# A change to a kernel

A Trainium2 kernel in Tile. Each change is traced through the code before it is run; then its result is given, and at the end why.

## The inputs

From the reference program:

~~~python
D_MODEL = 1024
BATCH = 1
SEQ = 1024
DEPTH = 1
DEC_BATCH = 1
DEC_SEQ = 64
PAST_LEN = 128
CHUNK = 64
EPS = 1e-6
ROPE_THETA = 10000.0
N_HEADS_A = 8
N_KV_A = 2
GROUP_A = N_HEADS_A // N_KV_A
HD_A = 64
D_ATT_A = N_HEADS_A * HD_A
D_KV_A = N_KV_A * HD_A
N_IDX_HEADS = 8
D_IDX = 32
D_QIDX = N_IDX_HEADS * D_IDX
IDX_SCALE = (N_IDX_HEADS * D_IDX) ** -0.5
TOPK_MAX = 256
Q_BLOCK = 128
POOL_WINDOWS = (2, 4, 8, 16)
N_POOL_GROUPS = 4
POOL_GROUP = 128
D_POOL = N_POOL_GROUPS * POOL_GROUP
POOL_HIST = 15
N_MEM = 256
N_HEADS_M = 4
HD_M = 128
D_MEM_ATT = N_HEADS_M * HD_M
N_BRANCH = 3
D_FF = -(-(8 * D_MODEL) // (3 * 256)) * 256
IN_WIDTHS = (D_ATT_A, D_KV_A, D_KV_A, D_QIDX, D_IDX, N_IDX_HEADS, D_POOL, D_MEM_ATT, N_BRANCH * D_MODEL)
D_IN = D_ATT_A + 2 * D_KV_A + D_QIDX + D_IDX + N_IDX_HEADS + D_POOL + D_MEM_ATT + N_BRANCH * D_MODEL
kernel_name = 'hybrid_dsa_pool_memory_streaming_step'
_drawn_inputs = setup_inputs
def setup_inputs(seed: int = 0) -> dict:
    key = jax.random.key(seed)
    ks = jax.random.split(key, 32)
    f32 = jnp.float32
    L = DEPTH
    def nrm(k, shape, scale):
        return jax.random.normal(k, shape, f32) * scale
    def gain(k, shape):
        return 1.0 + 0.1 * jax.random.normal(k, shape, f32)
    return {
        'x_prompt': nrm(ks[0], (BATCH, SEQ, D_MODEL), 1.0),
        'x_sample': nrm(ks[1], (DEC_BATCH, DEC_SEQ, D_MODEL), 1.0),
        'mem_prompt': nrm(ks[2], (BATCH, N_MEM, D_MODEL), 1.0),
        'cache_a_k': nrm(ks[3], (L, DEC_BATCH, PAST_LEN, N_KV_A, HD_A), 1.0),
        'cache_a_v': nrm(ks[4], (L, DEC_BATCH, PAST_LEN, N_KV_A, HD_A), 1.0),
        'cache_idx_k': nrm(ks[5], (L, DEC_BATCH, PAST_LEN, D_IDX), 1.0),
        'cache_pool': nrm(ks[6], (L, DEC_BATCH, POOL_HIST, D_POOL), 1.0),
        'cache_mem_k': nrm(ks[7], (L, DEC_BATCH, N_MEM, N_HEADS_M, HD_M), 1.0),
        'cache_mem_v': nrm(ks[8], (L, DEC_BATCH, N_MEM, N_HEADS_M, HD_M), 1.0),
        'g_mix': gain(ks[9], (L, D_MODEL)),
        'w_in': nrm(ks[10], (L, D_MODEL, D_IN), D_MODEL ** -0.5),
        'g_qa': gain(ks[11], (L, HD_A)),
        'g_ka': gain(ks[12], (L, HD_A)),
        'g_kidx': gain(ks[13], (L, D_IDX)),
        'g_qm': gain(ks[14], (L, HD_M)),
        'g_mem': gain(ks[15], (L, D_MODEL)),
        'w_mem_kv': nrm(ks[16], (L, D_MODEL, 2 * D_MEM_ATT), D_MODEL ** -0.5),
        'g_km': gain(ks[17], (L, HD_M)),
        'w_pool': nrm(ks[18], (L, N_POOL_GROUPS, POOL_GROUP, POOL_GROUP), POOL_GROUP ** -0.5),
        's_pool': gain(ks[19], (L, D_POOL)),
        'w_oa': nrm(ks[20], (L, D_ATT_A, D_MODEL), D_ATT_A ** -0.5),
        'w_ob': nrm(ks[21], (L, D_POOL, D_MODEL), D_POOL ** -0.5),
        'w_om': nrm(ks[22], (L, D_MEM_ATT, D_MODEL), D_MEM_ATT ** -0.5),
        'w_out': nrm(ks[23], (L, D_MODEL, D_MODEL), D_MODEL ** -0.5),
        'g_ffn': gain(ks[24], (L, D_MODEL)),
        'w_gate': nrm(ks[25], (L, D_MODEL, D_FF), D_MODEL ** -0.5),
        'w_up': nrm(ks[26], (L, D_MODEL, D_FF), D_MODEL ** -0.5),
        'w_down': nrm(ks[27], (L, D_FF, D_MODEL), D_FF ** -0.5),
    }
def setup_inputs(seed=0):
    import zlib
    import numpy as np
    out = dict(_drawn_inputs(seed))
    spreads = {}
    factors = {'g_qa': 4.926, 'g_qm': 8.0}
    for name, (base, spread) in spreads.items():
        noise = np.random.default_rng([zlib.crc32(name.encode()), seed]).standard_normal(out[name].shape)
        drawn = base * np.exp(spread * noise) if base else spread * noise
        out[name] = jnp.asarray(drawn.astype(out[name].dtype))
    for name, factor in factors.items():
        out[name] = (out[name] * factor).astype(out[name].dtype)
    return out
~~~

## The kernel

This version passes the check below. Parts that the changes do not touch are left out, as marked.

~~~python
from contextlib import ExitStack
import concourse.bass as bass
import concourse.tile as tile
from concourse import mybir
from concourse._compat import with_exitstack
from concourse.masks import make_identity
F32 = mybir.dt.float32
F32R = mybir.dt.float32r
AF = mybir.ActivationFunctionType
OP = mybir.AluOpType
AX = mybir.AxisListType
PSUM = bass.MemoryType.PSUM
DRAM = bass.MemoryType.DRAM
D = 1024
KT = D // 128
SEQ = 1024
DEC = 64
PAST = 128
T = SEQ + DEC
NB = 9
TS = [(b * 128, min(128, T - b * 128)) for b in range(NB)]
CH = [(0, 364), (364, 362), (726, 362)]
OCH = [(0, 384), (384, 384), (768, 320)]
SETS = [(0, 512), (512, 576)]
ACH = [(0, 256), (256, 256), (512, 288), (800, 288)]
EPS = 1e-6
HA, HDA = 8, 64
HI, DI = 8, 32
IDX_SCALE = (HI * DI) ** -0.5
NF = 2816 // 128
NP = NF // 2
NEG = -1e30
FPT, FSG = 3, 2
ACT_SEL = (3, 5, 7)
DVE_SEL = (8, 2, 4, 6)
INADM = -3.0e38
F16 = mybir.dt.float16
I32 = mybir.dt.int32
WINDOWS = (2, 4, 8, 16)
@with_exitstack
def encoder_step(ctx: ExitStack, tc: tile.TileContext, a: dict, o: list):
    nc = tc.nc
    V, A, G, PE, SP = nc.vector, nc.scalar, nc.gpsimd, nc.tensor, nc.sync
    const = ctx.enter_context(tc.tile_pool(name="const", bufs=1))
    wp = ctx.enter_context(tc.tile_pool(name="wp", bufs=1))
    wl = ctx.enter_context(tc.tile_pool(name="wl", bufs=1))
    dram = ctx.enter_context(tc.tile_pool(name="dram", bufs=1, space=DRAM))
    ps1_c = tc.tile_pool(name="ps1", bufs=1, space=PSUM)
# ... lines 49 to 51 left out
    ident = const.tile([128, 128], F32, name="ident")
    make_identity(nc, ident)
    ident_r = const.tile([128, 128], F32R, name="ident_r")
    V.tensor_copy(ident_r, ident)
    mone = const.tile([128, 1], F32, name="mone")
    V.memset(mone, -1.0)
    mhalf = const.tile([128, 8], F32, name="mhalf")
    V.memset(mhalf, -0.5)
    def bcast_row(dst, src, off, n):
        SP.dma_start(dst, bass.AP(tensor=src.tensor, offset=src.offset + off, ap=[[0, 128], [1, n]]))
    def col(name, src, n):
        t = const.tile([128, n], F32, name=name)
        SP.dma_start(t, src.rearrange("(c p) -> p c", p=128))
        return t
    def mm(dt=F32):
        return psum[0].tile([128, 512], dt, name="mm", tag="mm", bufs=n_mm[0])
    n_tr = [2]
    def tr(dt=F32):
        return psum[0].tile([128, 1024], dt, name="tr", tag="tr", bufs=n_tr[0])
    def lo_of(lo, src, hi):
        V.tensor_tensor(lo, src, hi.bitcast(F32), op=OP.subtract)
    turn = [0]
    third = [0]
    def round_hi(hi, src):
        turn[0] += 1
        if third[0] and (turn[0] % 2 or third[0] > 1):
            A.copy(hi, src)
        else:
            G.tensor_scalar(hi, src, 1.0, 1.0, op0=OP.mult, op1=OP.mult)
    def split_tiles():
        return [wl.tile([128, 1024], F32R, name=nm, tag=nm, bufs=2) for nm in ("whi", "wlo")]
    def wblock(src, shape, raw=None, hl_=None):
        n = 1
        for s in shape:
            n *= s
        letters = "abc"[:len(shape)]
        pat = f"p ({' '.join(letters)}) -> p {' '.join(letters)}"
        kw = {l: s for l, s in zip(letters, shape)}
        raw = (raw_tile() if raw is None else raw)[:, :n]
        hi, lo = [t[:, :n] for t in (hl_ or split_tiles())]
        SP.dma_start(raw.rearrange(pat, **kw), src)
        round_hi(hi, raw)
        lo_of(lo, raw, hi)
        return hi.rearrange(pat, **kw), lo.rearrange(pat, **kw)
    def matmul3(ps, pairs):
        n = len(pairs) * 3
        i = 0
        for lh, ll, rh, rl in pairs:
            for l, r in ((lh, rh), (lh, rl), (ll, rh)):
                PE.matmul(ps, l, r, start=i == 0, stop=i == n - 1)
                i += 1
    def rstd(r, ss, inv):
        G.tensor_scalar(r, ss, inv, EPS, op0=OP.mult, op1=OP.add)
        G.tensor_tensor(r, r, mhalf[:r.shape[0], :r.shape[1]], op=OP.pow)
    def transpose_split(src, n, hi, lo):
        for g in range(0, KT, 4):
            ps = mm()
            for k in range(4):
                PE.transpose(ps[:, k * 128:k * 128 + n], src[:n, (g + k) * 128:(g + k + 1) * 128], ident[:n, :n])
            pv = ps.rearrange("p (k t) -> p k t", t=128)[:, :, :n]
            A.copy(hi[:, g:g + 4], pv)
            lo_of(lo[:, g:g + 4], pv, hi[:, g:g + 4])
    def row_norm(pool, xt, n, g):
        h = pool.tile([128, D], F32, name="h", tag="h", bufs=2)
        ss = pool.tile([128, 1], F32, name="ss", tag="ss", bufs=3)
        A.activation(h[:n], xt[:n], AF.Square, accum_out=ss[:n])
        r = pool.tile([128, 1], F32, name="rs", tag="rs", bufs=3)
        rstd(r[:n], ss[:n], 1.0 / D)
        V.scalar_tensor_tensor(h[:n], xt[:n], r[:n], g[:n], op0=OP.mult, op1=OP.mult)
        return h
    def rope(pool, out, src, n, heads, hd, C, S):
        half = hd // 2
        sz = heads * hd
        t1 = pool.tile([128, 288], F32, name="rope1", tag="rope1", bufs=1)[:n, :sz].rearrange("p (h d) -> p h d", h=heads)
        t2 = pool.tile([128, 288], F32, name="rope2", tag="rope2", bufs=1)[:n, :sz].rearrange("p (h d) -> p h d", h=heads)
        V.tensor_tensor(t1, src, C[:n, None, :].to_broadcast([n, heads, hd]), op=OP.mult)
        V.tensor_tensor(t2[:, :, :half], src[:, :, half:], S[:n, None, :half].to_broadcast([n, heads, half]), op=OP.mult)
        V.tensor_tensor(t2[:, :, half:], src[:, :, :half], S[:n, None, half:].to_broadcast([n, heads, half]), op=OP.mult)
        V.tensor_tensor(out, t1, t2, op=OP.add)
    def token_major(w, b, n_out):
        t0, n = TS[b]
        ps = mm()[:n, :n_out]
        matmul3(ps, [(hh[:, k, t0:t0 + n], hl[:, k, t0:t0 + n], w[0][:, k], w[1][:, k]) for k in range(KT)])
        return ps
    def tm_weights(pool, src, n, bufs=1):
        hi = pool.tile([128, KT, n], F32R, name="tmhi", tag="tmhi", bufs=bufs)
        lo = pool.tile([128, KT, n], F32R, name="tmlo", tag="tmlo", bufs=bufs)
        step = 1024 // n
        for k0 in range(0, KT, step):
            k1 = min(KT, k0 + step)
            raw = wp.tile([128, 1024], F32, name="raw", tag="raw", bufs=3)[:, :(k1 - k0) * n]
            raw = raw.rearrange("p (k j) -> p k j", j=n)
            SP.dma_start(raw, src[:, k0:k1])
            round_hi(hi[:, k0:k1], raw)
            lo_of(lo[:, k0:k1], raw, hi[:, k0:k1])
        return hi, lo
    def chunks_of(n):
        return [(0, n)] if n <= 512 else [(0, n // 2), (n // 2, n // 2)]
    def bank_view(ps, n):
        c = chunks_of(n)
        return ps.rearrange("p (c x) -> p c x", x=512)[:, :len(c), :c[0][1]]
    def as_view(t, n):
        return t.rearrange("p (c x) -> p c x", x=chunks_of(n)[0][1])
    side_m = dram.tile([KT, 2, 128, T], F32, name="side_m")
    side_a = dram.tile([KT, 2, 128, T], F32, name="side_a")
    gate_b = dram.tile([KT, 128, T], F32, name="gate_b")
    q_a = dram.tile([T, 512], F32, name="q_a")
    q_m = dram.tile([T, 512], F32, name="q_m")
    k_t = dram.tile([128, 2, 2, SEQ + PAST + DEC], F32, name="k_t")
    v_a = dram.tile([T, 128], F32, name="v_a")
    mem_k = dram.tile([256, 512], F32, name="mem_k")
    mem_v = dram.tile([256, 512], F32, name="mem_v")
    def xrows(b):
        return a["x_prompt"][b * 128:(b + 1) * 128] if b < 8 else a["x_sample"]
    def raw_tile():
        return wp.tile([128, 1024], F32, name="raw", tag="raw", bufs=3)
    def head_norm(pool, ps, n, heads, hd, out):
        junk = pool.tile([128, 128], F32, name="hjunk", tag="hjunk", bufs=1)
        ss = pool.tile([128, heads], F32, name="hss", tag="hss", bufs=2)
        for h in range(heads):
            A.activation(junk[:n, :hd], ps[:, h * hd:(h + 1) * hd], AF.Square, accum_out=ss[:n, h:h + 1])
        r = pool.tile([128, heads], F32, name="hr", tag="hr", bufs=2)
        rstd(r[:n], ss[:n], 1.0 / hd)
        pv = ps.rearrange("p (h d) -> p h d", h=heads)
        V.tensor_tensor(out, pv, r[:n, :, None].to_broadcast([n, heads, hd]), op=OP.mult)
    def gate_block(w, xh_, xl_, ps):
        matmul3(ps, [(w[0][:, k], w[1][:, k], xh_[:, k], xl_[:, k]) for k in range(KT)])
    sel_c = tc.tile_pool(name="sel", bufs=1, side="right")
    sel = sel_c.__enter__()
    nkey = [128 * (b + 1) for b in range(8)] + [PAST + DEC]
    score = [sel.tile([128, nkey[b]], F32, name=f"score{b}") for b in range(NB)]
    hpool_c = tc.tile_pool(name="hpool", bufs=1, side="right")
    fil = hpool = hpool_c.__enter__()
    hh = hpool.tile([128, KT, T], F32R, name="hh")
    hl = hpool.tile([128, KT, T], F32R, name="hl")
    def fraw():
        return fil.tile([128, 1024], F32, name="fraw", tag="fraw", bufs=1)
    def fgate(f):
        return wblock(a["w_gates"][f], (KT, 128), fraw())
    def fps(cn):
        return psum[0].tile([128, 512], F32, name="fl", tag="fl", bufs=n_fl[0])[:, :cn]
    def fsig(w, c0, cn):
        ps = fps(cn)
        gate_block(w, hh[:, :, c0:c0 + cn], hl[:, :, c0:c0 + cn], ps)
        sg = fil.tile([128, 384], F32, name="fsg", tag="fsg", bufs=FSG)[:, :cn]
        A.activation(sg, ps, AF.Tanh, scale=0.5)
        return sg
    first = []
    ip_c = tc.tile_pool(name="idx", bufs=1)
    ip = ip_c.__enter__()
    with tc.tile_pool(name="xphase", bufs=1) as xp:
        gmix = xp.tile([128, D], F32, name="gmix")
        for b in range(NB):
            t0, n = TS[b]
            xt = xp.tile([128, D], F32, name="xt", tag="xt", bufs=2) if b % 2 else raw_tile()
# ... lines 207 to 209 left out
            junk = xp.tile([128, D], F16, name="xjunk", tag="xjunk", bufs=1)
            ss = xp.tile([128, 1], F32, name="ss", tag="ss", bufs=3)
            A.activation(junk[:n], xt[:n], AF.Square, accum_out=ss[:n])
            r = xp.tile([128, 1], F32, name="rs", tag="rs", bufs=3)
            rstd(r[:n], ss[:n], 1.0 / D)
            V.scalar_tensor_tensor(xt[:n], xt[:n], r[:n], gmix[:n], op0=OP.mult, op1=OP.mult)
            transpose_split(xt, n, hh[:, :, t0:t0 + n], hl[:, :, t0:t0 + n])
            if b in (0, 2):
                first.append(fgate(8 + len(first)))
    gqm_c = col("gqm_c", a["g_qm"], 1)
    gffn_c = col("gffn_c", a["g_ffn"], 8)
    spool_c = col("spool_c", a["s_pool"], 4)
    V.tensor_scalar(spool_c, spool_c, 0.5, None, op0=OP.mult)
    if True:
        cosi = ip.tile([128, NB, DI], F32, name="cosi")
        sini = ip.tile([128, NB, DI], F32, name="sini")
        SP.dma_start(cosi, a["cos_i"].rearrange("(b p) d -> p b d", p=128))
        SP.dma_start(sini, a["sin_i"].rearrange("(b p) d -> p b d", p=128))
        gk = ip.tile([128, DI], F32, name="gk")
        bcast_row(gk, a["g_kidx"], 0, DI)
        w = tm_weights(ip, a["w_idx"], 296)
        kstack = ip.tile([128, SEQ + PAST + DEC], F32R, name="kstack")
        def stack_key(src, n, c0):
            k4 = ip.tile([128, 4, DI], F32R, name="k4", tag="k4", bufs=2)
            A.copy(k4[:n, 0:2], src[:, None, :].to_broadcast([n, 2, DI]))
            V.tensor_tensor(k4[:n, 2:4], src[:, None, :].to_broadcast([n, 2, DI]),
                            k4[:n, 0:2].bitcast(F32), op=OP.subtract)
            ps = mm(F32R)
            PE.transpose(ps[:, :n], k4[:n].rearrange("p s d -> p (s d)"), ident_r[:n, :n])
            A.copy(kstack[:, c0:c0 + n], ps[:, :n])
        ck = ip.tile([128, DI], F32, name="ck")
        SP.dma_start(ck, a["cache_idx_k"])
        stack_key(ck, 128, SEQ)
        def idx_proj(b):
            t0, n = TS[b]
            ps = token_major(w, b, 296)
            junk = ip.tile([128, DI], F32, name="junk", tag="junk", bufs=1)
            ss = ip.tile([128, 1], F32, name="ss", tag="ss", bufs=2)
            A.activation(junk[:n], ps[:, 256:288], AF.Square, accum_out=ss[:n])
            r = ip.tile([128, 1], F32, name="r", tag="r", bufs=2)
            rstd(r[:n], ss[:n], 1.0 / DI)
            qk = ip.tile([128, 9, DI], F32, name="qk", tag="qk", bufs=2)
            A.copy(qk[:n, :8].rearrange("p h d -> p (h d)"), ps[:, :256])
            V.scalar_tensor_tensor(qk[:n, 8], ps[:, 256:288], r[:n], gk[:n], op0=OP.mult, op1=OP.mult)
            wv = ip.tile([128, HI], F32, name="wv", tag="wv", bufs=4)
            A.mul(wv[:n], ps[:, 288:296], IDX_SCALE)
            qr = ip.tile([128, 9, DI], F32, name="qr", tag="qr", bufs=3)
# ... lines 257 to 259 left out
        def idx_trans(b, qr, wv):
# ... lines 261 to 264 left out
            q4 = ip.tile([128, HI, 4, DI], F32R, name="q4", tag="q4", bufs=1)
# ... lines 266 to 269 left out
            qt = ip.tile([128, HI, 128], F32R, name="qt", tag="qt", bufs=2)
# ... lines 271 to 276 left out
        def idx_scores(b, qt, wv):
# ... lines 278 to 280 left out
            for h in range(HI):
                rl = ip.tile([128, 1024], F32, name="rl", tag="rl", bufs=2)
# ... lines 283 to 300 left out
    with tc.tile_pool(name="mem", bufs=1) as mp:
        gmem = mp.tile([128, D], F32, name="gmem")
        bcast_row(gmem, a["g_mem"], 0, D)
        gkm = mp.tile([128, 128], F32, name="gkm")
        bcast_row(gkm, a["g_km"], 0, 128)
        mh = mp.tile([128, KT, 256], F32R, name="mh")
        ml = mp.tile([128, KT, 256], F32R, name="ml")
        for i in range(2):
            xt = raw_tile()
            SP.dma_start(xt, a["mem_prompt"][i * 128:(i + 1) * 128])
            h = row_norm(mp, xt, 128, gmem)
            transpose_split(h, 128, mh[:, :, i * 128:(i + 1) * 128], ml[:, :, i * 128:(i + 1) * 128])
        for c in range(4):
            w = tm_weights(mp, a["w_mem_kv"][c], 256)
            for i in range(2):
# ... lines 316 to 319 left out
                kv = mp.tile([128, 2, 128], F32, name="kv", tag="kv", bufs=2)
# ... lines 321 to 330 left out
    bp_c = tc.tile_pool(name="bmix", bufs=1)
    bp = bp_c.__enter__()
    bh = bp.tile([128, 4, T], F32R, name="bh")
    bl = bp.tile([128, 4, T], F32R, name="bl")
    if True:
        W0 = 15 + SEQ + 15
        E_ = W0 + DEC
        phl_c = tc.tile_pool(name="phl", bufs=1)
        phl = phl_c.__enter__()
        pwh = phl.tile([128, 4, 128], F32R, name="pwh")
        pwl = phl.tile([128, 4, 128], F32R, name="pwl")
        with tc.tile_pool(name="pool", bufs=1) as pp:
            fix = pp.tile([128, 4, 16], F32, name="fix")
            SP.dma_start(fix, bass.AP(tensor=a["fix"].tensor, offset=a["fix"].offset, ap=[[0, 128], [16, 4], [1, 16]]))
            hist = raw_tile()
            SP.dma_start(hist[:15, :512], a["cache_pool"])
            hc = pp.tile([128, 4, 15], F32, name="hc")
# ... lines 348 to 350 left out
            A.copy(hc, ps[:, :64].rearrange("p (g t) -> p g t", g=4)[:, :, :15])
            pwr = raw_tile()[:, :512]
            SP.dma_start(pwr.rearrange("p (g j) -> p g j", g=4), a["w_pool"])
            round_hi(pwh.rearrange("p g j -> p (g j)"), pwr)
            lo_of(pwl.rearrange("p g j -> p (g j)"), pwr, pwh.rearrange("p g j -> p (g j)"))
            def pooled(g, ph, pl):
                for c0, cn in CH:
                    c1 = c0 + cn
                    ps = mm()[:, :cn]
                    matmul3(ps, [(pwh[:, g], pwl[:, g], ph[:, c0:c1], pl[:, c0:c1])])
                    A.activation(bh[:, g, c0:c1], ps, AF.Copy, scale=spool_c[:, g:g + 1])
                    V.scalar_tensor_tensor(bl[:, g, c0:c1], ps, spool_c[:, g:g + 1], bh[:, g, c0:c1].bitcast(F32),
                                           op0=OP.mult, op1=OP.subtract)
            wait = []
            for g, win in enumerate(WINDOWS):
                wts = [pp.tile([128, 1024], F32R, name=nm, tag=nm, bufs=1) for nm in ("uhi", "ulo")]
                wh, wlo = wblock(a["w_ub"][g], (KT, 128), None, wts)
                e = pp.tile([128, E_], F32, name="e", tag="e", bufs=1)
                V.memset(e[:, 0:15], 0.0)
                G.tensor_scalar(e[:, 15 + SEQ:W0], hc[:, g], 1.0, 1.0, op0=OP.mult, op1=OP.mult)
                for c0, cn in CH:
                    ps = mm()
                    gate_block((wh, wlo), hh[:, :, c0:c0 + cn], hl[:, :, c0:c0 + cn], ps[:, :cn])
                    m = min(cn, SEQ - c0)
                    A.copy(e[:, 15 + c0:15 + c0 + m], ps[:, :m])
# ... lines 376 to 382 left out
                tails = pp.tile([16, 2, 128], F32, name="tails", tag="tails", bufs=1)
# ... lines 384 to 387 left out
                while step < win:
                    nxt = pp.tile([128, E_], F32, name="pw", tag="pw", bufs=2)
# ... lines 390 to 394 left out
                ph = phl.tile([128, T], F32R, name="ph", tag="ph", bufs=1)
                pl = phl.tile([128, T], F32R, name="pl", tag="pl", bufs=1)
# ... lines 397 to 401 left out
    with tc.tile_pool(name="qm", bufs=1) as tp:
        for half in range(2):
            w = tm_weights(tp, a["w_qm"][half], 256)
            for b in range(NB):
# ... lines 406 to 409 left out
                qn = tp.tile([128, 2, 128], F32, name="qn", tag="qn", bufs=2)
# ... lines 411 to 413 left out
    with tc.tile_pool(name="qa", bufs=1) as qp:
        cosa = qp.tile([128, NB, HDA], F32, name="cosa")
        sina = qp.tile([128, NB, HDA], F32, name="sina")
        def tables(gname, scale=None):
            SP.dma_start(cosa, a["cos_a"].rearrange("(b p) d -> p b d", p=128))
            SP.dma_start(sina, a["sin_a"].rearrange("(b p) d -> p b d", p=128))
            g1 = qp.tile([128, HDA], F32, name="g1", tag="g1", bufs=2)
            g2 = qp.tile([128, HDA], F32, name="g2", tag="g2", bufs=2)
# ... lines 422 to 430 left out
        for half in range(2):
            w = tm_weights(qp, a["w_qa"][half], 256)
            for b in range(NB):
                t0, n = TS[b]
                ps = token_major(w, b, 256)
                qn = qp.tile([128, 4, HDA], F32, name="qn", tag="qn", bufs=2)
                head_norm(qp, ps, n, 4, HDA, qn[:n])
                qr = qp.tile([128, 4, HDA], F32, name="qr", tag="qr", bufs=2)
                rope(qp, qr[:n], qn[:n], n, 4, HDA, cosa[:, b], sina[:, b])
                SP.dma_start(q_a[t0:t0 + n, half * 256:(half + 1) * 256], qr[:n].rearrange("p h d -> p (h d)"))
        def key_split(src, n):
            kd = qp.tile([128, 2, 2, 2, HDA], F32R, name="kd", tag="kd", bufs=2)
            bc = src[:, :, None, :].to_broadcast([n, 2, 2, HDA])
            A.copy(kd[:n, :, 0], bc)
            V.tensor_tensor(kd[:n, :, 1], bc, kd[:n, :, 0].bitcast(F32), op=OP.subtract)
            return kd
        def keys_t(kd, n, c0):
            ps = mm(F32R)
            for j in range(4):
                PE.transpose(ps[:, j * 128:j * 128 + n],
                             kd[:n, j // 2, j % 2].rearrange("p s d -> p (s d)"), ident_r[:n, :n])
            kt = qp.tile([128, 2, 2, 128], F32R, name="kt", tag="kt", bufs=2)
            A.copy(kt[:, :, :, :n].rearrange("p k s t -> p (k s) t"), ps.rearrange("p (j t) -> p j t", j=4)[:, :, :n])
            SP.dma_start(k_t[:, :, :, c0:c0 + n], kt[:, :, :, :n].bitcast(F32))
        kc = raw_tile()[:, :128]
        SP.dma_start(kc, a["cache_a_k"])
        last = (key_split(kc.rearrange("p (k d) -> p k d", k=2), 128), 128, SEQ)
        tables("g_ka")
        w = tm_weights(qp, a["w_kv"], 256)
        for b in range(NB):
            t0, n = TS[b]
            ps = token_major(w, b, 256)
            kn = qp.tile([128, 4, HDA], F32, name="qn", tag="qn", bufs=2)[:, :2]
            head_norm(qp, ps[:, :128], n, 2, HDA, kn[:n])
            kr = qp.tile([128, 4, HDA], F32, name="qr", tag="qr", bufs=2)
            rope(qp, kr[:n, :2], kn[:n], n, 2, HDA, cosa[:, b], sina[:, b])
            A.copy(kr[:n, 2:].rearrange("p h d -> p (h d)"), ps[:, 128:])
            kf = kr[:n, :2].rearrange("p h d -> p (h d)")
            vf = kr[:n, 2:].rearrange("p h d -> p (h d)")
            SP.dma_start(o[2][t0:t0 + n] if b < 8 else o[8], kf)
            SP.dma_start(o[3][t0:t0 + n] if b < 8 else o[9], vf)
            SP.dma_start(v_a[t0:t0 + n], vf)
            kd = key_split(kr[:n, :2], n)
            if last:
                keys_t(*last)
            last = (kd, n, t0 if b < 8 else SEQ + PAST)
        keys_t(*last)
    def fill_gate(base, dst, f0=0, f1=KT):
        for f in range(f0, f1):
            w = fgate(base + f)
            for c0, cn in CH:
                SP.dma_start(dst[f, :, c0:c0 + cn], fsig(w, c0, cn))
    def fill_ob():
        for f in range(KT):
            if f % 2 == 0:
                ow = wblock(a["w_ob"][f:f + 2].rearrange("f p k j -> p f k j"), (2, 4, 128), fraw())
            for c0, cn in CH:
                c1 = c0 + cn
                pt = fil.tile([128, 384], F32, name="fpt", tag="fpt", bufs=3)[:, :cn]
                SP.dma_start(pt, gate_b[f, :, c0:c1])
                ps = fps(cn)
                matmul3(ps, [(ow[0][:, f % 2, k], ow[1][:, f % 2, k], bh[:, k, c0:c1], bl[:, k, c0:c1]) for k in range(4)])
                V.scalar_tensor_tensor(pt, pt, 1.0, ps, op0=OP.add, op1=OP.mult)
                SP.dma_start(side_m[f, 1, :, c0:c1], pt)
    om_w, kv_p = {}, []
    def merge_bufs(src, f, c0, c1):
        t = gp.tile([128, 2, 384], F32, name="gt", tag="gt", bufs=4)[:, :, :c1 - c0]
        SP.dma_start(t, src[f, :, :, c0:c1].rearrange("s p t -> p s t"))
        return t[:, 0], t[:, 1]
    def fill_om(f, ci, other=False):
        if f not in om_w:
            raw = raw_tile()
            hi, lo = split_tiles() if f < 4 else [kv_p[0].tile([128, 1024], F32R, name=f"om{nm}{f}") for nm in "hl"]
            SP.dma_start(raw.rearrange("p (f k j) -> p f k j", f=2, k=4), a["w_om"][f:f + 2].rearrange("f p k j -> p f k j"))
            round_hi(hi, raw)
            lo_of(lo, raw, hi)
            om_w[f] = om_w[f + 1] = [t.rearrange("p (f k j) -> p f k j", f=2, k=4) for t in (hi, lo)]
        ow = om_w[f]
        c0, cn = OCH[ci]
        c1 = c0 + cn
        gt, pin = merge_bufs(side_m, f, c0, c1)
        ps = mm()[:, :cn] if other else fps(cn)
        matmul3(ps, [(ow[0][:, f % 2, k], ow[1][:, f % 2, k], bh[:, k, c0:c1], bl[:, k, c0:c1]) for k in range(4)])
        V.scalar_tensor_tensor(gt, gt, 1.0, ps, op0=OP.add, op1=OP.mult)
        G.tensor_tensor(pin, pin, gt, op=OP.add)
        SP.dma_start(side_a[f, 1, :, c0:c1], pin)
    for c0, cn in CH:
        for f, w in enumerate(first):
            SP.dma_start(gate_b[f, :, c0:c0 + cn], fsig(w, c0, cn))
    fill_gate(8, gate_b, 2, 8)
    fill_gate(16, side_m[:, 0], 0, 8)
    fill_ob()
    MS = 128 ** -0.5
    if True:
        moh, mol = bh, bl
        gp_c = tc.tile_pool(name="gp", bufs=1)
        gp = gp_c.__enter__()
        with tc.tile_pool(name="matw", bufs=1) as mp:
            def mem_softmax(ps, n):
                pv = ps[:n].rearrange("p (h m) -> p h m", h=2)
                mx = mp.tile([128, 2], F32, name="mx", tag="mx", bufs=3)[:n]
                V.tensor_reduce(mx, pv, axis=AX.X, op=OP.max)
                V.tensor_scalar(mx, mx, -MS, None, op0=OP.mult)
                ex = mp.tile([128, 2, 256], F32, name="ex", tag="ex", bufs=2)[:n]
                sm = mp.tile([128, 2], F32, name="sm", tag="sm", bufs=3)[:n]
                for h in range(2):
                    A.activation(ex[:, h], pv[:, h], AF.Exp, bias=mx[:, h:h + 1], scale=MS, accum_out=sm[:, h:h + 1])
                V.reciprocal(sm, sm)
                for h in range(2):
                    G.tensor_scalar(ex[:, h], ex[:, h], sm[:, h:h + 1], 0.5, op0=OP.mult, op1=OP.mult)
                return ex
            def probs_t(ex, n):
                pt = mm()
                for j in range(4):
                    PE.transpose(pt[:, j * 128:j * 128 + n], ex[:, j // 2, (j % 2) * 128:(j % 2) * 128 + 128], ident[:n, :n])
                return pt.rearrange("p (j t) -> p j t", j=4)[:, :, :n]
            def mem_tiles(ksrc, vsrc, half):
                cs = slice(half * 256, half * 256 + 256)
                kc = raw_tile()[:, :512].rearrange("p (i c) -> p i c", i=2)
                SP.dma_start(kc, ksrc[:, cs].rearrange("(i p) c -> p i c", p=128))
                vc = raw_tile()[:, :512].rearrange("p (i c) -> p i c", i=2)
                SP.dma_start(vc, vsrc[:, cs].rearrange("(i p) c -> p i c", p=128))
                pt = mm()
                for h in range(2):
                    for i in range(2):
                        PE.transpose(pt[:, h * 256 + i * 128:h * 256 + i * 128 + 128], kc[:, i, h * 128:(h + 1) * 128], ident)
                return pt, vc
            def queries(t0, n, half):
                qn = mp.tile([128, 256], F32, name="qn", tag="qn", bufs=2)[:n]
                SP.dma_start(qn, q_m[t0:t0 + n, half * 256:half * 256 + 256])
                ps = mm()
                for h in range(2):
                    PE.transpose(ps[:, h * n:(h + 1) * n], qn[:, h * 128:(h + 1) * 128], ident[:n, :n])
                return ps[:, :2 * n]
            for half in range(2):
                hs2 = slice(2 * half, 2 * half + 2)
                pt, vc = mem_tiles(mem_k, mem_v, half)
                kh = mp.tile([128, 512], F32R, name="kh", tag="kh", bufs=1)
                kl = mp.tile([128, 512], F32R, name="kl", tag="kl", bufs=1)
                A.copy(kh, pt)
                lo_of(kl, pt, kh)
                vh = mp.tile([128, 2, 256], F32R, name="vh", tag="vh", bufs=1)
                vl = mp.tile([128, 2, 256], F32R, name="vl", tag="vl", bufs=1)
                A.copy(vh, vc)
                lo_of(vl, vc, vh)
                def query_of(t):
                    ps = queries(t * 128, 128, half)
                    qh = mp.tile([128, 256], F32R, name="qh", tag="qh", bufs=2)
                    ql = mp.tile([128, 256], F32R, name="ql", tag="ql", bufs=2)
                    A.activation(qh, ps, AF.Copy, scale=gqm_c)
                    V.scalar_tensor_tensor(ql, ps, gqm_c, qh.bitcast(F32), op0=OP.mult, op1=OP.subtract)
                    return qh, ql
                def probs_of(qh, ql):
                    lg = mm()
                    for h in range(2):
                        hs = slice(h * 128, (h + 1) * 128)
                        ms = slice(h * 256, (h + 1) * 256)
                        matmul3(lg[:, ms], [(qh[:, hs], ql[:, hs], kh[:, ms], kl[:, ms])])
                    return mem_softmax(lg, 128)
                def values_of(t, ex, pp_):
                    i = t % 2
                    if i == 0:
                        pp_[:] = [mp.tile([128, 4, 256], F32R, name="ph", tag="ph", bufs=1),
                                  mp.tile([128, 4, 256], F32R, name="pl", tag="pl", bufs=1)]
# ... lines 595 to 610 left out
                def sample(t):
                    if t == 1:
                        pt, vc = mem_tiles(a["cache_mem_k"], a["cache_mem_v"], half)
                        kct = raw_tile()[:, :512]
                        A.copy(kct, pt)
                        sm_[:] = [vc, kct]
                    if t == 2:
                        ps = queries(SEQ, 64, half)
                        qs = mp.tile([128, 128], F32, name="qss", tag="qss", bufs=1)
# ... lines 620 to 627 left out
                    if t == 6:
                        pt = probs_t(sm_[3], 64)
                        pT = mp.tile([128, 256], F32, name="pTs", tag="qn", bufs=2).rearrange("p (j t) -> p j t", j=4)
# ... lines 631 to 650 left out
    OM_ORDER = (2, 0, 1)
# ... lines 652 to 655 left out
    kv_c = tc.tile_pool(name="kvp", bufs=1)
    kT = kv_c.__enter__().tile([128, 2, 2, SEQ + PAST + DEC], F32R, name="kT")
    def load_keys(c0, c1):
        SP.dma_start(kT[:, :, :, c0:c1].bitcast(F32), k_t[:, :, :, c0:c1])
# ... lines 660 to 664 left out
    def select(tag, tiles, on_act):
        ns = len(tiles)
        def small(name, dt=F32):
            return hpool.tile([128, ns], dt, name=f"{name}_{tag}")
        junk = hpool.tile([128, max(nkey[b] for b in tiles)], F16, name=f"junk_{tag}")
# ... lines 670 to 685 left out
        def count(bias, scale=None):
            for j, b, n, nk, k in cols:
                sc = score[b][:n]
                bj = 0.0 if bias is None else bias[:n, j:j + 1]
                sj = ssum[:n, j:j + 1]
                if on_act:
                    A.activation(junk[:n, :nk], sc, AF.Sign, bias=bj,
                                 scale=1.0 if scale is None else scale[:n, j:j + 1], accum_out=sj)
                else:
                    V.tensor_scalar(junk[:n, :nk], sc, bj, None, op0=OP.is_ge, op1=OP.add, accum_out=sj)
        def signed(b, n, j):
            V.tensor_scalar(score[b][:n], score[b][:n], sgn[:n, j:j + 1], None, op0=OP.mult)
# ... lines 698 to 748 left out
    ramp = hpool.tile([128, 1024], F16, name="ramp")
# ... lines 750 to 754 left out
    ps2_c = tc.tile_pool(name="ps2", bufs=1, space=PSUM)
    psum[0] = ps2_c.__enter__()
    n_mm[0], n_fl[0] = 2, 1
    kv2_c = tc.tile_pool(name="kvp2", bufs=1, side="right")
    kvp = kv2_c.__enter__()
    kv_p.append(kvp)
    vb = kvp.tile([128, 10, 2, 2, HDA], F32R, name="vb")
    mix_d = dram.tile([KT, 128, T], F32, name="mix_d")
    mrg = [(f, cc) for f in range(KT) for cc in (3, 0)]
    aoh, aol = bh, bl
    ORDER = (0, 2, 1, 3)
    KEYS_AT = {8: (512, SEQ)}
    with tc.tile_pool(name="att", bufs=1, side="right") as ap_:
        def wide(name):
            return ap_.tile([128, 1024], F32, name=name, tag="pr", bufs=10)
# ... lines 770 to 778 left out
        def queries_t(b):
            t0, n = TS[b]
            q = raw_tile()[:, :512].rearrange("p (h d) -> p h d", h=HA)
            ld = SP.dma_start(q[:n].rearrange("p h d -> p (h d)"), q_a[t0:t0 + n])
            if b in KEYS_AT:
                with tc.issue_after(ld.ins):
                    load_keys(*KEYS_AT[b])
            qs = ap_.tile([128, HA, 2, HDA], F32R, name="qs", tag="qs", bufs=1)
            A.copy(qs[:n, :, 0], q[:n])
            G.tensor_tensor(qs[:n, :, 1], q[:n], qs[:n, :, 0].bitcast(F32), op=OP.subtract)
            ps = tr(F32R)
            for h in range(HA):
                PE.transpose(ps[:, h * 128:h * 128 + n], qs[:n, h].rearrange("p s d -> p (s d)"), ident_r[:n, :n])
            qT = ap_.tile([128, HA, 128], F32R, name="qT", tag="qT", bufs=2)
            A.copy(qT[:, :, :n], ps.rearrange("p (h t) -> p h t", h=HA)[:, :, :n])
            return qT
        def softmax(b, kv, qT):
            n, nk, k0 = TS[b][1], nkey[b], 0 if b < 8 else SEQ
            if True:
                probs = []
                sm = ap_.tile([128, 4], F32, name="sm", tag="sm", bufs=4)[:n]
                for g in ORDER:
                    h = kv * 4 + g
                    if nk > 512:
                        lg = tr()
                    elif g in (0, 1):
                        lp = tr()
                        lg = lp[:, :512]
                    else:
                        lg = lp[:, 512:]
                    for i, (c, cn) in enumerate(chunks_of(nk)):
                        for s in range(2):
                            PE.matmul(lg[:n, i * 512:i * 512 + cn], qT[:, h, :n], kT[:, kv, s, k0 + c:k0 + c + cn],
                                      start=s == 0, stop=s == 1)
                    pr = wide("pr")[:n, :nk]
                    mx = ap_.tile([128, 1], F32, name="mx", tag="mx", bufs=4)[:n]
                    V.tensor_tensor_reduce(as_view(pr, nk), bank_view(lg, nk)[:n], as_view(score[b][:n], nk),
                                           scale=1.0, scalar=3.4e38, op0=OP.add, op1=OP.min, accum_out=mx)
                    A.activation(pr, pr, AF.Exp, bias=mx, scale=-1.0, accum_out=sm[:, len(probs):len(probs) + 1])
                    probs.append(pr)
                G.tensor_tensor(sm, sm, mone[:n].to_broadcast([n, 4]), op=OP.pow)
                for j, pr in enumerate(probs):
                    G.tensor_scalar(pr, pr, sm[:, j:j + 1], 0.5, op0=OP.mult, op1=OP.mult)
                return probs
        def values(b, kv, probs):
            t0, n = TS[b]
            nk = nkey[b]
            blocks = [(j * 128, 128, j) for j in range(nk // 128)] if b < 8 else [(0, 128, 8), (128, 64, 9)]
            if True:
                acc = psum[0].tile([128, 512], F32, name="acc", tag="acc", bufs=1)[:, :4 * n]
                nj = len(blocks)
                for ji, (c, cn, vi) in enumerate(blocks):
                    pt = mm() if rest or mrg or ji % 3 != 2 else fps(512)
                    for i in range(4):
                        PE.transpose(pt[:cn, i * n:(i + 1) * n], probs[i][:, c:c + cn], ident[:n, :n])
                    ph = ap_.tile([128, 512], F32R, name="ph", tag="ph", bufs=3)[:cn, :4 * n]
                    pl = ap_.tile([128, 512], F32R, name="pl", tag="pl", bufs=3)[:cn, :4 * n]
                    A.copy(ph, pt[:cn, :4 * n])
                    lo_of(pl, pt[:cn, :4 * n], ph)
                    vv = vb[:cn, vi, kv].rearrange("p s d -> p (s d)")
                    for i, r in enumerate((ph, pl)):
                        PE.matmul(acc, vv, r, start=ji == 0 and i == 0, stop=ji == nj - 1 and i == 1)
                ot = ap_.tile([128, 2, 256], F32, name="ot", tag="ot", bufs=1)[:, :, :2 * n]
                A.copy(ot[0:64, 0], acc[64:128, :2 * n])
                A.copy(ot[64:128, 0], acc[0:64, 2 * n:])
                V.tensor_tensor(ot[0:64, 1], acc[0:64, :2 * n], ot[0:64, 0], op=OP.add)
                V.tensor_tensor(ot[64:128, 1], acc[64:128, 2 * n:], ot[64:128, 0], op=OP.add)
                av = ot[:, 1].rearrange("p (c t) -> p c t", c=2)
                cs = slice(kv * 2, kv * 2 + 2)
                A.copy(aoh[:, cs, t0:t0 + n], av)
                G.tensor_tensor(aol[:, cs, t0:t0 + n], av, aoh[:, cs, t0:t0 + n].bitcast(F32), op=OP.subtract)
        todo = None
        for i in range(4):
            fill_om(*rest.pop(0), other=i % 3 > 0)
        def fill(upto, n=0):
            while rest and (n > 0 or OM_ORDER.index(rest[0][1]) <= upto):
                fill_om(*rest.pop(0))
                n -= 1
        oa_w = {}
        def merge_unit(f, cc):
            if f not in oa_w:
                oa_w[f] = oa_w[f + 1] = wblock(a["w_oa"][f:f + 2].rearrange("f p k j -> p f k j"), (2, 4, 128))
            ow = oa_w[f]
            c0, cn = ACH[cc]
            t = raw_tile()[:, :2 * cn].rearrange("p (s t) -> p s t", s=2)
            SP.dma_start(t, side_a[f, :, :, c0:c0 + cn].rearrange("s p t -> p s t"))
            ps = fps(cn)
            matmul3(ps, [(ow[0][:, f % 2, k], ow[1][:, f % 2, k], aoh[:, k, c0:c0 + cn], aol[:, k, c0:c0 + cn]) for k in range(4)])
            V.scalar_tensor_tensor(t[:, 0], t[:, 0], 1.0, ps, op0=OP.add, op1=OP.mult)
            G.tensor_tensor(t[:, 1], t[:, 1], t[:, 0], op=OP.add)
            SP.dma_start(mix_d[f, :, c0:c0 + cn], t[:, 1])
        def merges(n):
            for _ in range(n):
                merge_unit(*mrg.pop(0))
        AFTER = {(5, 0): 2, (5, 1): 3, (4, 0): 3, (4, 1): 3, (3, 0): 2, (3, 1): 3}
        for b in (8, 6, 7, 2, 0, 1, 5, 4, 3):
            qT = queries_t(b)
            for kv in range(2):
                probs = softmax(b, kv, qT)
                if todo:
                    fill(OM_ORDER.index(min(todo[0] // 3, 2)))
                    values(*todo)
                todo = (b, kv, probs)
                fill(-1, 1)
                merges(AFTER.get(todo[:2], 0))
        values(*todo)
    kv2_c.__exit__(None, None, None)
    kv_c.__exit__(None, None, None)
    sel_c.__exit__(None, None, None)
    ps2_c.__exit__(None, None, None)
    third[0] = 1
    yp_c = tc.tile_pool(name="yp", bufs=1, side="right")
    yp = yp_c.__enter__()
    ys = [None, yp.tile([128, KT, SETS[1][1]], F32, name="y1")]
    y_d = dram.tile([KT, 128, T], F32, name="y_d")
    mix_c, mixed = [], []
    for i in (1, 0):
        if i == 0:
            y0_c = tc.tile_pool(name="y0p", bufs=1, side="right")
            y0p = y0_c.__enter__()
            ys[0] = y0p.tile([128, KT, SETS[0][1]], F32, name="y0")
        mix_c.append(tc.tile_pool(name=f"mix{i}", bufs=1, side="right"))
        mix = mix_c[-1].__enter__()
        mixed.insert(0, [mix.tile([128, KT, SETS[i][1]], F32R, name=f"x{nm}{i}") for nm in "hl"])
    ps3_c = tc.tile_pool(name="ps3", bufs=1, space=PSUM)
    psum[0] = ctx.enter_context(ps3_c)
    n_mm[0] = 8
    for k in range(KT):
        for i, (t0, n) in enumerate(SETS):
            SP.dma_start(ys[i][:, k], a["x_t"][k][:, t0:t0 + n])
    gp_c.__exit__(None, None, None)
    row_c = tc.tile_pool(name="row", bufs=1)
    row = row_c.__enter__()
    for f in range(KT):
        sides = row.tile([128, 2, T], F32, name="side", tag="side", bufs=3)
        m0, m1 = ACH[1][0], ACH[3][0]
        SP.dma_start(sides[:, :, m0:m1], side_a[f, :, :, m0:m1].rearrange("s p t -> p s t"))
        if f % 2 == 0:
            ow = wblock(a["w_oa"][f:f + 2].rearrange("f p k j -> p f k j"), (2, 4, 128))
        for c0, c1 in ((0, m0), (m1, T)):
            SP.dma_start(sides[:, 1, c0:c1], mix_d[f, :, c0:c1])
        for cc in (2, 0, 1, 3):
            c0, cn = ACH[cc]
            c1 = c0 + cn
            gt, pin = sides[:, 0, c0:c1], sides[:, 1, c0:c1]
            if cc in (1, 2):
                ps = mm()[:, :cn]
                matmul3(ps, [(ow[0][:, f % 2, k], ow[1][:, f % 2, k], aoh[:, k, c0:c1], aol[:, k, c0:c1]) for k in range(4)])
                V.scalar_tensor_tensor(gt, gt, 1.0, ps, op0=OP.add, op1=OP.mult)
                G.tensor_tensor(pin, pin, gt, op=OP.add)
            i = int(c0 >= SETS[1][0])
            d = slice(c0 - SETS[i][0], c1 - SETS[i][0])
            A.copy(mixed[i][0][:, f, d], pin)
            lo_of(mixed[i][1][:, f, d], pin, mixed[i][0][:, f, d])
    row_c.__exit__(None, None, None)
    bp_c.__exit__(None, None, None)
    ones = yp.tile([128, 128], F32, name="ones")
    V.memset(ones, 1.0)
    def halves(i):
        t0, n = SETS[i]
        return [(t0, n // 2), (t0 + n // 2, n // 2)]
    def out_proj(i, between={}):
        t0, n = SETS[i]
        sq = y0p.tile([128, 576], F32, name="sq", tag="sq", bufs=2)
        y = ys[i]
        for f in range(KT):
            if f in between:
                between[f]()
            wo = wblock(a["w_out"][f], (KT, 128))
            for c0, cn in ([(t0, n)] if n <= 512 else halves(i)):
# ... lines 949 to 955 left out
                else:
                    s2 = y0p.tile([128, 576], F32, name="s2", tag="s2", bufs=1)[:, d0:d1]
# ... lines 958 to 960 left out
    def norm_stat(i, sq):
# ... lines 962 to 966 left out
        r = yp.tile([128, 5], F32, name="rn", tag="rn", bufs=2)[:, :len(starts)]
        V.tensor_scalar(r, pc[:, :len(starts)], 1.0 / D, EPS, op0=OP.mult, op1=OP.add)
        G.tensor_tensor(r, r, mhalf[:, :len(starts)], op=OP.pow)
        dgs = [yp.tile([128, 128], F32, name="dg", tag="dg", bufs=5) for s in starts]
        for j, dg in enumerate(dgs):
            V.tensor_scalar(dg, ident, r[:, j:j + 1], None, op0=OP.mult)
        return dgs, starts
    def norm_rows(i, dgs, starts):
        n = SETS[i][1]
        rb = yp.tile([128, 576], F32, name="rb", tag="rb", bufs=1)
        for c0 in range(0, n, 512):
            ps = mm()
            js = [j for j in range(len(starts)) if c0 <= j * 128 < c0 + 512]
            for j in js:
                s = j * 128
# ... lines 982 to 986 left out
    def combos(pool, i):
        h = SETS[i][1] // 2
        return [[pool.tile([128, 4, h], F32R, name=f"{nm}{q}") for q in range(7)] for nm in ("hi", "lo")]
    def block_sums(i, k, rb, H, sums, b12_hl=None):
        n = SETS[i][1]
        h = n // 2
        hb = [fa.tile([128, 1024], F32, name="fr", tag="fr", bufs=2) for e in range(2)]
# ... lines 994 to 1008 left out
    def pair_product(name, p, sets, outs, finish):
        raws = []
        for e in range(2):
            raw = raw_tile() if (name == "w_up") == (p >= EARLY) else fa.tile([128, 1024], F32, name="fr", tag="fr", bufs=2)
# ... lines 1013 to 1016 left out
        def wsum(eng, x, op, z):
            t = fa.tile([128, 512], F32, name="ws", tag="ws", bufs=4)
            eng.tensor_tensor(t, x, z, op=op)
            return t
        def product(dst, w, q, start, stop, then):
            if turn2[0] % 2 == 0:
                pair_w[:] = split_tiles()
            c = slice(512 * (turn2[0] % 2), 512 * (turn2[0] % 2) + 512)
            turn2[0] += 1
# ... lines 1026 to 1037 left out
        def banks():
            return {i: mm()[:, :SETS[i][1] // 2] for i in sets}
# ... lines 1040 to 1044 left out
        def add(t, ps):
            return lambda i: V.tensor_tensor(t[i], ps[i], t[i], op=OP.add)
# ... lines 1047 to 1057 left out
    def direct(p, between={}):
# ... lines 1059 to 1061 left out
        g = fu.tile([128, 2, n], F32, name="tg", tag="tg", bufs=2)
# ... lines 1063 to 1078 left out
    def hidden(p, sets):
        def out(i, nm, bufs):
            h = SETS[i][1] // 2
            return fu.tile([128, 2, 2, h], F32, name=f"{nm}{i}", tag=f"{nm}{i}", bufs=bufs)
        g = {i: out(i, "tg", 2) for i in sets}
        def gate_last(i, t, ps):
            A.activation(t, ps, AF.Silu)
            A.activation(g[i][:, 0], g[i][:, 0], AF.Silu)
            A.activation(g[i][:, 1, 1], g[i][:, 1, 1], AF.Silu)
        pair_product("w_gate", p, sets, g, gate_last)
        v = {i: out(i, "tu", 1) for i in sets}
        def up_last(i, t, ps):
            t0, n = SETS[i]
            gi, vi = g[i], v[i]
            V.tensor_tensor(gi[:, 0], vi[:, 0], gi[:, 0], op=OP.mult)
            SP.dma_start(u_d[p][0, :, t0:t0 + n], gi[:, 0].rearrange("p c t -> p (c t)"))
            V.tensor_tensor(gi[:, 1, 0], ps, gi[:, 1, 0], op=OP.mult)
            V.tensor_tensor(gi[:, 1, 1], vi[:, 1, 1], gi[:, 1, 1], op=OP.mult)
            SP.dma_start(u_d[p][1, :, t0:t0 + n], gi[:, 1].rearrange("p c t -> p (c t)"))
        pair_product("w_up", p, sets, v, up_last)
    EARLY = 2
    turn2, pair_w = [0], []
    u_d = [dram.tile([2, 128, T], F32, name=f"u{p}") for p in range(NP)]
    sq0 = out_proj(0)
    mix_c[1].__exit__(None, None, None)
    hp0_c = tc.tile_pool(name="h0", bufs=1)
    HH = [combos(hp0_c.__enter__(), 0)]
    fa_c = tc.tile_pool(name="fa", bufs=1)
    fa = fa_c.__enter__()
    b12_c = tc.tile_pool(name="b12", bufs=1)
    b12_p = b12_c.__enter__()
    b12_hl = [b12_p.tile([128, 4, 256], F32R, name=f"b12{nm}") for nm in "hl"]
    def first_sums():
        rb = norm_rows(0, *st.pop())
        for k in range(4):
            sums = [fa.tile([128, 512], F32, name="ws", tag="ws", bufs=4) for _ in range(2)]
            block_sums(0, k, rb, HH[0], [t[:, e * 256:e * 256 + 256] for t in sums for e in range(2)], b12_hl)
# ... lines 1116 to 1120 left out
    hp1_c = tc.tile_pool(name="h1", bufs=1)
    HH.append(combos(hp1_c.__enter__(), 1))
    third[0] = 2
    fu_c = tc.tile_pool(name="fu0", bufs=1, side="right")
    fu = fu_c.__enter__()
    def second_sums(k, rb):
        block_sums(1, k, rb, HH[1], [fa.tile([128, 512], F32, name="ws", tag="ws", bufs=4) for e in range(4)])
# ... lines 1128 to 1133 left out
    dn_c = tc.tile_pool(name="dn", bufs=1, side="right")
    dn = dn_c.__enter__()
    fu_c = tc.tile_pool(name="fu", bufs=1, side="right")
# ... lines 1137 to 1144 left out
    late_c = tc.tile_pool(name="late", bufs=1)
    late = late_c.__enter__()
    for c0, cn in CH:
        acc = [mm()[:, :cn] for f in range(KT)]
        for kb in range(NF):
# ... lines 1150 to 1152 left out
            uf = up_.tile([128, 364], F32, name="uf", tag="uf", bufs=nb)[:, :cn]
            SP.dma_start(uf, u_d[p][e, :, c0:c0 + cn])
            wh, wlo = wblock(a["w_down"][kb], (KT, 128), *(() if first_kb else (
                late.tile([128, 1024], F32, name="raw2", tag="raw2", bufs=4),
                [late.tile([128, 1024], F32R, name=nm, tag=nm, bufs=4) for nm in ("wh2", "wl2")])))
            uh, ul = [up_.tile([128, 364], F32R, name=nm, tag=nm, bufs=nb)[:, :cn] for nm in ("uh", "ul")]
# ... lines 1159 to 1163 left out
        for f in range(KT):
            yt = late.tile([128, 364], F32, name="yt", tag="yt", bufs=12)[:, :cn]
# ... lines 1166 to 1170 left out
_OUTS = [(1, 1024, 1024), (1, 64, 1024), (1, 1, 1024, 2, 64), (1, 1, 1024, 2, 64), (1, 1, 1024, 32), (1, 1, 15, 512),
         (1, 1, 256, 4, 128), (1, 1, 256, 4, 128), (1, 1, 64, 2, 64), (1, 1, 64, 2, 64), (1, 1, 64, 32), (1, 1, 15, 512)]
_FLAT = [(KT, 128, T), None, (1024, 128), (1024, 128), (1024, 32), (15, 512),
         (256, 512), (256, 512), (64, 128), (64, 128), (64, 32), (15, 512)]
def _rope_tables(np, half):
    inv = np.float32(10000.0) ** (-np.arange(half, dtype=np.float32) / np.float32(half))
    pos = np.concatenate([np.arange(SEQ), PAST + np.arange(DEC), np.zeros(NB * 128 - T, np.int64)]).astype(np.float32)
    ang = pos[:, None] * inv[None, :].astype(np.float32)
    c, s = np.cos(ang), np.sin(ang)
    return np.concatenate([c, c], 1).astype(np.float32), np.concatenate([-s, s], 1).astype(np.float32)
def kernel(**inputs):
# ... lines 1182 to 1185 left out
    def cols(w, n):
        k, m = w.shape
        return w.reshape(k // 128, 128, m // n, n).transpose(2, 1, 0, 3)
# ... lines 1189 to 1214 left out
    for name, v in arr.items():
        v = np.ascontiguousarray(v)
        arrays[f"in_{name}_dram"] = v
        aps[name] = nc.dram_tensor(f"in_{name}_dram", v.shape, mybir.dt.from_np(v.dtype), kind="ExternalInput").ap()
    outs = [nc.dram_tensor(f"out_{i}_dram", s, F32, kind="ExternalOutput").ap() if s else None for i, s in enumerate(_FLAT)]
# ... lines 1220 to 1226 left out
~~~

## The check

Each version is built for the chip and then run in the instruction-level simulator with its race detector on. The run must end, and the outputs must be finite and agree with the reference within bounds. A version can fail by a data race, a semaphore race, a deadlock, NaN or inf, wrong values, a read of memory that it has not written, or a refusal by the build. The simulator fills memory that was never written with NaN and refuses most reads of bytes that still belong to an earlier tile. Tile gives a tile its slot at its first write; tiles of one tag take their slots in the order in which the code first writes them, while other ready work may be reordered; a deadlock over slots is found when the kernel is built.

## Change 1, to the kernel above

~~~diff
--- before.py
+++ after.py
@@ -500,7 +500,7 @@
     def fill_om(f, ci, other=False):
         if f not in om_w:
             raw = raw_tile()
-            hi, lo = split_tiles() if f < 4 else [kv_p[0].tile([128, 1024], F32R, name=f"om{nm}{f}") for nm in "hl"]
+            hi, lo = split_tiles() if f < 4 else [kv_p[0].tile([128, 1024], F32R, name=f"om{nm}{f}", tag=f"om{nm}{f}", bufs=1) for nm in "hl"]
             SP.dma_start(raw.rearrange("p (f k j) -> p f k j", f=2, k=4), a["w_om"][f:f + 2].rearrange("f p k j -> p f k j"))
             round_hi(hi, raw)
             lo_of(lo, raw, hi)
@@ -855,12 +855,14 @@
                 fill_om(*rest.pop(0))
                 n -= 1
         oa_w = {}
+        MS_TAGS = [f"om{nm}{f}" for f in (4, 6) for nm in "hl"]
         def merge_unit(f, cc):
             if f not in oa_w:
                 oa_w[f] = oa_w[f + 1] = wblock(a["w_oa"][f:f + 2].rearrange("f p k j -> p f k j"), (2, 4, 128))
             ow = oa_w[f]
             c0, cn = ACH[cc]
-            t = raw_tile()[:, :2 * cn].rearrange("p (s t) -> p s t", s=2)
+            tag = MS_TAGS[len(mrg) % 4]
+            t = kvp.tile([128, 1024], F32, name="ms", tag=tag, bufs=1)[:, :2 * cn].rearrange("p (s t) -> p s t", s=2)
             SP.dma_start(t, side_a[f, :, :, c0:c0 + cn].rearrange("s p t -> p s t"))
             ps = fps(cn)
             matmul3(ps, [(ow[0][:, f % 2, k], ow[1][:, f % 2, k], aoh[:, k, c0:c0 + cn], aol[:, k, c0:c0 + cn]) for k in range(4)])
~~~

### Trace

1. The diff by hunk.
 - `fill_om`: the tiles for f >= 4 gain explicit tags `omh4`, `oml4`, `omh6`, `oml6` with `bufs=1`, in the pool `kvp`. Shape and dtype are unchanged.
 - `MS_TAGS` lists `[omh4, oml4, omh6, oml6]`.
 - `merge_unit`: the staging tile `t` leaves the `raw` tag (3 slots in `wp`) for a `kvp` tile named `ms`, F32 [128, 1024], under `MS_TAGS[len(mrg) % 4]`.

2. Space and shapes. F32 and F32R [128, 1024] are both 4096 bytes per partition, so a shared slot does not grow. The largest view is 2*288 = 576 columns of 1024. The explicit tag equals the name that was the default. `kvp` closes after the last `values(*todo)`, so the pool is alive. Closed.

3. Operands. `t` stays in SBUF. The DMA writes it, VectorE reads `t[:, 0]` with `ps`, and GpSimd adds `t[:, 1]` and `t[:, 0]`, both SBUF. `ps` is touched by VectorE and not by GpSimd. Every column read is filled by the DMA from `side_a`. Legal.

4. Which tag does each merge take? `merge_unit(*mrg.pop(0))` evaluates the pop before the body runs, and `mrg` starts with 8*2 = 16 entries. The first call therefore sees length 15, index 3: `oml6`. The second sees 14, index 2: `omh6`. The third takes `oml4`, the fourth `omh4`, the fifth `oml6` again. The last sees 0: `omh4`. The AFTER counts are 2+3+3+3+2+3 = 16, so all are consumed.

5. Are the om weights dead at the first merge? It runs when `todo` becomes (5, 0). The definition of `rest` is in lines left out; the printed `OM_ORDER.index(rest[0][1]) <= upto` calls for units grouped by chunk in the order 2, 0, 1, and the count assumes f = 0..7 within each chunk, 24 in all.
 - The four initial pops leave 20, if no unseen line pops before them. Trip (8,0): `fill(-1, 1)` leaves 19.
 - Trip (8,1): todo b=8 gives 8//3 = 2, index 0; the three chunk-2 units left go (16), then one more: 15.
 - Trips (6,0), (6,1), (7,0), (7,1), (2,0): one each, leaving 10.
 - Trip (2,1): todo b=2 gives upto 1; two chunk-0 units go (8), then one: 7.
 - Trips (0,0), (0,1), (1,0), (1,1): leaving 3.
 - Trip (5,0): the earlier todo (1,1) has upto 1, which flushes nothing; the single fill leaves 2. Then `merges(2)`.
 The two left are (6,1) and (7,1). They run at trip (5,1), where 5//3 = 1 has index 2 and flushes everything. A few earlier pops in unseen lines would not alter this, since (2,1) brings the count back to 8 as long as a chunk-0 unit was still waiting.

6. What do these two read? `om_w[6]` and `om_w[7]` are one pair, in `omh6` and `oml6`. The matmuls read `ow[0]` and `ow[1]`, thus both tiles, after the first two merges have asked for exactly these slots.

7. Could the fills simply be scheduled ahead of the merge's DMA? Their weights are loaded, and their `gt` tile comes from `gp`. Their PSUM tile is `fps(cn)`, tag `fl`, with `n_fl[0]` set to 1. The first merge's `ps = fps(cn)` is earlier in code for that tag, so it takes the one slot first. Its matmuls do not need `t`, but its only reader, `V.scalar_tensor_tensor(t[:, 0], t[:, 0], 1.0, ps, ...)`, does. The chain:
 - the merge's `t` needs slot `oml6`, released after the matmuls of (6,1) and (7,1);
 - the matmuls of (6,1) need `fl`, released after the merge's scalar_tensor_tensor;
 - that instruction needs `t`.
 This closes on itself. First writes of one tag keep code order, so no reordering frees it.

8. Remaining places. `omh4` and `oml4` are asked for first at trip (5,1), after the flush, so their readers come earlier and these close. The `wblock` of the first merge needs `whi`/`wlo`, last read by fills of f < 4, already issued. Removing `t` from `raw` only relieves that tag.

9. Forecast. The fault met first is the slot cycle among `oml6`, `fl` and the first merge, found at build on any schedule under the order in step 5. The doubt is the unseen `rest`: had all f < 4 units been run before attention, `rest` would be empty by (5,0) and the version would pass. Overwriting of live weights is not expected, since the slot is withheld. A deadlock is expected.

Verdict before the run: it deadlocks (chance of passing: 17 in 100).

### Result

The version deadlocked.

~~~text
DeadlockException: Deadlock detected!
Tile ms_9961 (needed by I-9962, InstDMACopy from kernel.py::866) is waiting for a slot of tag 'oml6' of pool 'kvp2' (bufs=1); all of that tag's slots are held by oml6_8563.
Tile ms_9979 (needed by I-9980, InstDMACopy from kernel.py::866) is waiting for a slot of tag 'omh6' of pool 'kvp2' (bufs=1); all of that tag's slots are held by omh6_8562.
Tile ms_10359 (needed by I-10360, InstDMACopy from kernel.py::866) is waiting for a slot of tag 'oml4' of pool 'kvp2' (bufs=1); all of that tag's slots are held by ms_10149.
Tile ms_10377 (needed by I-10378, InstDMACopy from kernel.py::866) is waiting for a slot of tag 'omh4' of pool 'kvp2' (bufs=1); all of that tag's slots are held by ms_10167.
Tile fl_9981 (needed by I-9982, InstMatmult from kernel.py::101) is waiting for a slot of tag 'fl' (without tag= or offset=, a tile's tag is its name) of pool 'ps2' (bufs=1); all of that tag's slots are held by fl_9963.
Tile whi_10501 (needed by I-10504, InstTensorScalarPtr from kernel.py::80) is waiting for a slot of tag 'whi' (without tag= or offset=, a tile's tag is its name) of pool 'wl' (bufs=2); all of that tag's slots are held by whi_10186, whi_9956.
Tile raw_11042 (needed by I-11045, InstDMACopy from kernel.py::92) is waiting for a slot of tag 'raw' (without tag= or offset=, a tile's tag is its name) of pool 'wp' (bufs=3); all of that tag's slots are held by raw_10500, raw_10689, raw_10952.
Tile ot_10334 (needed by I-10335, InstTensorCopy from kernel.py::842) is waiting for a slot of tag 'ot' (without tag= or offset=, a tile's tag is its name) of pool 'att' (bufs=1); all of that tag's slots are held by ot_10142.
Tile acc_10437 (needed by I-10447, InstMatmult from kernel.py::840) is waiting for a slot of tag 'acc' (without tag= or offset=, a tile's tag is its name) of pool 'ps2' (bufs=1); all of that tag's slots are held by acc_10267.
[cut]
~~~

## Trying a fix

Step 7 found this cycle: ms_9961 waits for oml6_8563 and ms_9979 for omh6_8562, while fl_9963, held for the first merge, blocks the fills that read them. The first two merges need the om4 slots, whose last fill precedes them, and om6 from the third on.

~~~diff
--- before.py
+++ after.py
@@ -856,5 +856,5 @@
                 n -= 1
         oa_w = {}
-        MS_TAGS = [f"om{nm}{f}" for f in (4, 6) for nm in "hl"]
+        MS_TAGS = [f"om{nm}{f}" for f in (6, 4) for nm in "hl"]
         def merge_unit(f, cc):
             if f not in oa_w:
~~~

Indices 3 and 2 now give oml4 and omh4. By step 5's count, (5,1) is filled before merges(2), and (6,1) and (7,1) are flushed before the third merge asks for oml6. In the failed run ms_10149 and ms_10167 already held the om4 slots although fl_9963 was stuck, so their readers came earlier. Slot sizes stay the same. What remains is a hidden fault behind this one, or left-out use of these tiles. Chance of passing: 93 in 100.

The patched version passed the check.

The run confirms that the new tag order breaks the cycle and that no second fault shows in this check; the patched version was not run on a chip. The patch cures the fault: all sixteen merges keep the om slots, and no fill moves. For "and om6 from the third on": merges three and four take them, the fifth is back at `oml4`, and the four tags repeat in that order. The order of `rest` is left out, so its count stays an assumption.

## Why change 1 failed

Tiles of one tag are first written in code order, by the check's stated rules. So a tile that needs a slot whose last reader comes later in the code deadlocks when its user already holds the single slot, here `fl`, which that reader needs. In the kernel before the change, `t = raw_tile()` used `raw`, three slots, none of which holds the split om weights that the fills read.

On a chip. The build stops while the instructions are being ordered, so no program exists and nothing reaches a chip.

The trace in hindsight. The forecast was right, and by the real cause. Step 7 decided it, on the tag order of step 4 and the count of step 5. The result settles the doubt in step 9: oml6_8563 is still held, so `rest` was not empty at the first merge, though the exact number left is not printed.

Step 8 holds: ms_10149 and ms_10167 did get `oml4` and `omh4`. That the patched version passes with these two slots asked for first agrees with it. The trace named no second fault, and none showed.

To carry over. When a staging tile is moved onto a tag whose slot holds live weights, list the readers of those weights that come later in the code, and check whether any of them must wait, for a slot (here the one slot of `fl`, which the new tile's user already holds) or for anything else, until work that needs the new tile is done.
